# A change to a kernel

A Trainium2 kernel in raw Bass. Each change is traced through the code before it is run; then its result is given, and at the end why.

## The inputs

From the reference program:

~~~python
D_MODEL = 1024
BATCH = 1
SEQ = 512
DEPTH = 2
GDN_HEADS = 4
GDN_DK = 128
GDN_DV = 128
GDN_CHUNK = 64
CONV_K = 4
MLA_HEADS = 8
MLA_Q_LORA = 384
MLA_KV_LORA = 256
MLA_NOPE = 128
MLA_ROPE = 64
MLA_DV = 128
ROPE_THETA = 10000.0
Q_BLOCK = 128
LRU_WIDTH = 512
LRU_BLOCKS = 8
LRU_BW = LRU_WIDTH // LRU_BLOCKS
RG_C = 8.0
RMS_EPS = 1e-6
L2_EPS = 1e-6
GDN_WIDTH = GDN_HEADS * GDN_DV
MLA_WIDTH = MLA_HEADS * MLA_DV
MIX_WIDTH = GDN_WIDTH + MLA_WIDTH + LRU_WIDTH
MLA_QK = MLA_NOPE + MLA_ROPE
IN_SPLITS = (GDN_HEADS * GDN_DK, GDN_HEADS * GDN_DK, GDN_WIDTH, GDN_HEADS, GDN_HEADS, GDN_WIDTH,
             MLA_Q_LORA, MLA_KV_LORA, MLA_ROPE, MLA_WIDTH,
             LRU_WIDTH, LRU_WIDTH)
IN_WIDTH = sum(IN_SPLITS)
DEPTH_2 = 1
GRID_W = 64
CTX_LEN = 256
HEAD_DIM = 64
A_HEADS = 4
R_HEADS = 4
R_DK = 64
R_DV = 128
A_QK = A_HEADS * 2 * HEAD_DIM
A_V = A_HEADS * 2 * HEAD_DIM
R_QK = R_HEADS * R_DK
R_V = R_HEADS * R_DV
D_IN = 2 * A_QK + A_V + 2 * R_QK + 2 * R_V
def setup_inputs(seed=0):
    out = dict(first_inputs(seed))
    for name, value in second_inputs(seed + 1).items():
        if name != "x":
            out[name + "_2"] = value
    return out
def setup_inputs(seed=0):
    import zlib
    import numpy as np
    out = dict(_drawn_inputs(seed))
    spreads = {}
    factors = {'gdn_out_norm': 3.857,
     'mla_q_norm': 8.0,
     'mla_kv_norm': 8.0,
     'lru_b_r': 26.781,
     'lru_b_i': 20.252,
     'lambda_q2_2': 3.178,
     'lambda_k2_2': 8.0,
     'ret_norm_g_2': 3.54,
     'dattn_norm_g_2': 2.95}
    for name, (base, spread) in spreads.items():
        noise = np.random.default_rng([zlib.crc32(name.encode()), seed]).standard_normal(out[name].shape)
        drawn = base * np.exp(spread * noise) if base else spread * noise
        out[name] = __import__('jax').numpy.asarray(drawn.astype(out[name].dtype))
    for name, factor in factors.items():
        out[name] = (out[name] * factor).astype(out[name].dtype)
    return out
~~~

## The kernel

This version passes the check below. Parts that the changes do not touch are left out, as marked.

~~~python
import math
from contextlib import ExitStack
import numpy as np
import concourse.bass as bass
from concourse import mybir
P = 128
S = 512
D = 1024
KD = D // P
L = 2
CH = S // P
GH = 4
MH = 8
QL, KVL = 3, 2
LW = 4
NMIX = 16
# ... lines 17 to 27 left out
K0, Q0, V0, GZ0, LX0, LZ0, MQ0, MKV0, MKR, MZ0, NPROJ = 0, 4, 8, 12, 16, 20, 24, 27, 29, 30, 38
UQ0, UK0, UV0, NSTREAM = 38, 50, 58, 66
# ... lines 30 to 34 left out
K_ID, K_TRI, K_BIG, K_BIGT, K_PERM, K_COS, K_SIN, K_ONE, K_EPS, K_MHALF, NCONST = (
    0, 128, 256, 384, 512, 640, 1152, 1664, 1665, 1666, 1666 + 16)
def slots_of(plan):
    at, n = {}, 0
    for st in plan:
        if st[0] == "ada":
            at[st] = n
            n += 1
        elif st[0] == "proj":
            i = st[1]
            if i < UQ0:
                at[st] = n
                n += 1
            else:
                group, first = (2, UQ0) if i < UK0 else (4, UK0) if i < UV0 else (CH, UV0)
                if (i - first) % group == 0:
                    n += 1
                at[st] = n - 1
    return at, n
def layer_plan():
    rest = iter(range(NPROJ))
    plan = [("norm",), ("gates",), ("ada", 0)]
    def fill(n=1):
        plan.extend(("proj", next(rest)) for _ in range(n))
    fill(2)
    plan.append(("decay",))
    fill(2)
    plan.append(("l2sum", 0))
    fill()
    plan.append(("l2row", 0))
    fill(3)
    plan.append(("l2sum", 1))
    fill()
    plan.append(("l2row", 1))
    fill(4)
    for c in range(CH):
        plan.append(("prep", c))
        fill()
        plan.append(("first", c))
    for li in range(1, LEVELS + 1):
        plan += [("u", li, 0), ("u", li, 1)]
        fill()
        plan += [("x", li, 0), ("x", li, 1)]
    plan += [("wn", c) for c in range(CH)]
    for c in range(CH):
        plan.append(("value", c))
        fill()
        plan.append(("state", c))
        fill()
        plan.append(("gdnout", c))
    plan.append(("latsum",))
    plan.append(("lrugate", 0))
    plan.append(("lrugate", 1))
    fill()
    plan += [("latrow",), ("lrugate", 2), ("lrugate", 3)]
    plan += [("proj", i) for i in rest]
    spread, ada = [], iter(range(1, ADA_LAYER))
    for n, st in enumerate(plan):
        spread.append(st)
        if n >= 3 and st[0] in ("proj", "l2sum", "l2row", "prep", "decay") and not ("u", 1, 0) in spread:
            t = next(ada, None)
            if t is not None:
                spread.append(("ada", t))
# ... lines 98 to 105 stand in the diff
        plan.append(("proj", t))
        if t - UK0 < 4:
            plan.append(("rope", t - UK0))
    return plan
PLAN = layer_plan()
SLOT_AT, SLOT_OUT = slots_of(PLAN)
NSLOT = SLOT_OUT + 2 * KD
# ... lines 113 to 117 left out
def first_block(nc, stream, cols, gates_w, lru_w, mk, bf, xT, CST, cond, mod):
    ctx = ExitStack()
    with ctx:
        def sb(name, shape, dt=F32):
            return ctx.enter_context(nc.sbuf_tensor(name, shape, dt))
        def sem(name):
            return ctx.enter_context(nc.semaphore(name))
        bank = [ctx.enter_context(nc.psum_tensor(f"bank{i}", [P, 512], F32)) for i in range(8)]
        bank4 = [b[:].rearrange("p (h t) -> p h t", h=4) for b in bank]
        hT = sb("hT", [P, KD, S])
        mixed = sb("mixed", [P, NMIX, S])
# ... lines 129 to 133 left out
        wlru = sb("wlru", [P, LW, 2, P])
        arena = sb("arena", [P, 21 * 1024])
        lruu = sb("lruu", [P, LW, S])
# ... lines 137 to 148 left out
        lr = part(12, 4).rearrange("p (j t) -> p j t", j=LW)
        li_ = part(16, 4).rearrange("p (j t) -> p j t", j=LW)
        la = part(20, 4).rearrange("p (j t) -> p j t", j=LW)
        lm = part(24, 4).rearrange("p (j t) -> p j t", j=LW)
# ... lines 153 to 170 left out
        cpar, npar = small(456, 4), small(460, 4)
# ... lines 172 to 179 left out
        ident = CST[:, K_ID:K_ID + P]
# ... lines 181 to 183 left out
        s = {n: sem(n) for n in (
            "small_in squared norm_sum norm_sqrt norm_rec norm_row h_ready gates_mm soft_v soft_a "
            "decay_mm decay_v decay_a proj_mm conv_step silu_done evict_a square_done l2_sum l2_sqrt l2_rec "
            "l2_row l2_done prep_mm prep_v first_mm inv_v u_mm u_sb x_mm wn_mm wn_sb vn_mm vn_sb state_mm "
            "state_v osq_a osum_v opow_p on_v ot_mm gdn_done ada_mm ada_v lat_sq lat_sum lat_sqrt lat_rec lat_row lat_done "
            "lru_mm lru_sig lru_a lru_v rope_mm rope_v s_mm max_v exp_a soft2_v t_mm pt_v pt_a pv_mm mla_done out_mm x_done "
# ... lines 190 to 192 left out
        def proj_emptied(eng, i):
            if i < NPROJ and on_dve(i):
                eng.wait_ge(s["conv_step"], 4 * (count_before(i, True) + 1))
            elif i < GZ0:
                raise AssertionError
            else:
                eng.wait_ge(s["evict_a"], i - count_before(min(i, NPROJ), True) + 1)
# ... lines 200 to 204 left out
        ROPE_AT = {a[0]: n for n, a in enumerate([st[1:] for st in PLAN if st[0] == "rope"])}
        def rope_src(j):
            return MKR if j == 4 else UQ0 + 8 + j
        def evict_n(i):
            return i - count_before(min(i, NPROJ), True) + 1
# ... lines 210 to 216 left out
        with nc.Fori(0, L) as layer:
            with nc.Block() as block:
# ... lines 219 to 235 left out
                def _(pe):
# ... lines 237 to 245 left out
                    def row_of(dst, colv):
                        return mm(dst, colv.to_broadcast([P, P]), ident, start=True, stop=True)
# ... lines 248 to 266 left out
                    def proj(i):
# ... lines 268 to 277 left out
                        elif i < UK0:
                            t = i - UQ0
# ... lines 280 to 287 left out
                        elif i < UV0:
# ... lines 289 to 307 left out
                        if used:
                            owed.append(i)
                    def ada(t):
# ... lines 311 to 319 left out
                        owed.append(t)
# ... lines 321 to 328 left out
                    def l2sum(g):
# ... lines 330 to 333 left out
                        for h in range(GH):
                            for c in range(CH):
                                o = 32 + g * 16 + c * 4 + h
                                last = mm(bank[2][:, o:o + 1], mixed[:, 4 + 4 * g + h, c * P:(c + 1) * P], one,
# ... lines 338 to 350 left out
                    def prep(c):
# ... lines 352 to 363 left out
                        for h in range(GH):
                            last = nc.tensor.transpose(bank4[4][:, h, :], kT[:, c, h, :], ident)
                        last.then_inc(s["prep_mm"], 1)
                        for h in range(GH):
                            last = nc.tensor.transpose(bank4[5][:, h, :], vT[:, c, h, :], ident)
                        last.then_inc(s["prep_mm"], 1)
                    def first(c):
# ... lines 371 to 373 left out
                        for h in range(GH):
                            last = nc.tensor.transpose(bank4[6][:, h, :], nA[:, c, h, :], ident)
# ... lines 376 to 412 left out
                    def value(c):
# ... lines 414 to 422 left out
                    def state(c):
# ... lines 424 to 435 left out
                    def gdnout(c):
# ... lines 437 to 439 left out
                        for h in range(GH):
                            last = nc.tensor.transpose(bank4[7][:, h, :], on[:, h, :], ident)
                        last.then_inc(s["ot_mm"], 1)
                    def latsum():
# ... lines 444 to 449 left out
                        last.then_inc(s["lat_sum"], 1)
                    def latrow():
# ... lines 452 to 457 left out
                    def lrugate(j):
# ... lines 459 to 461 left out
                        else:
                            pe.wait_ge(s["lru_sig"], 2 * j)
                        for g in range(2):
                            mm(bank[3 + g][:], wlru[:, j, g, :], lruu[:, j, :], start=True, stop=True).then_inc(s["lru_mm"], 1)
                    def rope(j):
                        pe.wait_ge(s["evict_a"], evict_n(rope_src(j)))
# ... lines 468 to 473 left out
                    def scores(n):
# ... lines 475 to 477 left out
                        if n == 0:
                            pe.wait_ge(s["evict_a"], evict_n(NSTREAM - 1))
                            pe.wait_ge(s["rope_v"], 15)
                            pe.wait_ge(s["lru_sig"], 8)
# ... lines 482 to 488 left out
                    def turn(n):
# ... lines 490 to 493 left out
                        for k in range(q + 1):
                            last = nc.tensor.transpose(bank4[4 + n % 2][:, k, :], Pr[:, n % 3, k * P:(k + 1) * P], ident)
# ... lines 496 to 506 left out
                    def out(o):
                        if o >= 2:
                            pe.wait_ge(s["x_done"], o - 1)
                        if o == 0:
                            pe.wait_ge(s["mla_done"], MH)
                            pe.wait_ge(s["gdn_done"], CH)
                            pe.wait_ge(s["lru_v"], 24)
                        for half in range(2):
                            w = slot(SLOT_OUT + 2 * o + half)
                            for k in range(8):
                                last = mm(bank[o % 2][:], w[:, k * P:(k + 1) * P], mixed[:, half * 8 + k, :],
# ... lines 518 to 521 left out
                            owed.append(o)
                    do = {"norm": norm, "gates": gates, "proj": proj, "decay": decay, "l2sum": l2sum, "l2row": l2row,
                          "ada": ada, "prep": prep, "first": first, "u": u, "x": x_, "wn": wn, "value": value, "state": state,
                          "gdnout": gdnout, "latsum": latsum, "latrow": latrow, "lrugate": lrugate, "rope": rope}
# ... lines 526 to 538 left out
                def _(act):
                    af = nc.scalar.activation
                    def norm():
                        for k in range(KD):
# ... lines 543 to 547 left out
                            af(hT[:, k, :], xT[:, k, :], ACT.Square).then_inc(s["squared"], 1)
                        act.wait_ge(s["norm_sqrt"], 1)
                        af(hs, hs, ACT.Sqrt, bias=epsc, scale=1.0 / D).then_inc(s["norm_sqrt"], 1)
                    def gates():
                        act.wait_ge(s["soft_v"], 1)
                        gb = bank[7][:, 64:96].rearrange("p (c n) -> p c n", c=CH)
                        af(eb.rearrange("p (c n) -> p c n", c=CH), gb[:, :, 0:4], ACT.Exp, scale=-1.0).then_inc(s["soft_a"], 1)
                        af(ealog, col[:, C_ALOG:C_ALOG + 4], ACT.Exp).then_inc(s["soft_a"], 1)
                        act.wait_ge(s["soft_v"], 3)
                        af(e1, az, ACT.Exp, scale=-1.0).then_inc(s["soft_a"], 1)
                        act.wait_ge(s["soft_v"], 4)
                        af(ln1, w1, ACT.Ln).then_inc(s["soft_a"], 1)
                    def decay():
                        for c in range(CH):
                            act.wait_ge(s["decay_mm"], 2 + c)
                            af(X[:, c], bank4[3 + c], ACT.Exp).then_inc(s["decay_a"], 1)
                        act.wait_ge(s["decay_v"], 6)
                        af(egl, gl, ACT.Exp).then_inc(s["decay_a"], 1)
                        af(egc, gcc, ACT.Exp).then_inc(s["decay_a"], 1)
                        af(ekd, kdx, ACT.Exp).then_inc(s["decay_a"], 1)
                        for c in range(CH):
# ... lines 569 to 571 left out
                            af(nA[:, c], nA[:, c], ACT.Exp, scale=-1.0).then_inc(s["decay_a"], 1)
                            af(at[:, c], at[:, c], ACT.Exp).then_inc(s["decay_a"], 1)
                    def proj(i):
                        b = bank[i % 2]
                        if i < GZ0:
# ... lines 577 to 580 left out
                            if i < V0:
                                act.wait_ge(s["silu_done"], i + 1)
                                af(mixed[:, 4 + i, :].rearrange("p (c t) -> p c t", c=CH), dst, ACT.Square
# ... lines 584 to 588 left out
                        if GZ0 <= i < LX0:
                            af(mixed[:, i - GZ0, :], b[:], ACT.Silu).then_inc(s["evict_a"], 1)
                        elif LZ0 <= i < MQ0:
                            af(mixed[:, 12 + i - LZ0, :], b[:], ACT.Silu).then_inc(s["evict_a"], 1)
                        elif MQ0 <= i < MKR:
                            af(lat[:, i - MQ0, :], b[:], ACT.Copy).then_inc(s["evict_a"], 1)
                        elif i == MKR:
                            af(kpe[:], b[:], ACT.Copy).then_inc(s["evict_a"], 1)
                        elif i < NPROJ:
                            if i == MZ0:
                                act.wait_ge(s["l2_sum"], 2)
# ... lines 600 to 607 stand in the diff
                                dst = qpe[:, i - UQ0 - 8, :]
                            elif i < UV0:
                                dst = kn[:, i - UK0, :]
                            else:
                                half, c = divmod(i - UV0, CH)
                                dst = vtok[:, c, half * 512:(half + 1) * 512]
                            af(dst, b[:], ACT.Copy).then_inc(s["evict_a"], 1)
                    def l2sum(g):
                        act.wait_ge(s["l2_sum"], g + 1)
                        af(nrm[:, g * 16:g * 16 + 16], bank[2][:, 32 + g * 16:48 + g * 16], ACT.Sqrt, bias=epsc
# ... lines 618 to 628 left out
                    def value(c):
# ... lines 630 to 633 left out
                    def state(c):
# ... lines 635 to 640 left out
                    def latsum():
                        for k in range(QL + KVL):
                            act.wait_ge(s["evict_a"], evict_n(MQ0 + k))
# ... lines 644 to 646 left out
                        act.wait_ge(s["lat_sqrt"], 2)
                        af(ls, ls, ACT.Sqrt, bias=epsc).then_inc(s["lat_sqrt"], 1)
                    def lrugate(j):
                        for g in range(2):
                            act.wait_ge(s["lru_mm"], 2 * j + g + 1)
                            cb = (C_BR, C_BI)[g] + j
                            if j == 0 and g == 0:
# ... lines 654 to 670 stand in the diff
                    sc = float((128 + 64) ** -0.5)
                    for n in range(len(ATT) + 2):
                        if n < len(ATT):
                            h, q = ATT[n]
                            nk = (q + 1) * P
                            act.wait_ge(s["max_v"], 2 * (n + 1))
                            if n >= 3:
                                act.wait_ge(s["t_mm"], n - 2)
                            af(Pr[:, n % 3, 0:nk], bank[2 + n % 2][:, 0:nk], ACT.Exp, bias=mx[:, n % 4:n % 4 + 1], scale=sc,
# ... lines 680 to 688 left out
                def _(dve):
                    v = nc.vector
                    n_of = {}
                    def step(name, ins, wait=False):
                        n_of[name] = n_of.get(name, 0) + 1
                        ins.then_inc(s[name], 1)
                        if wait:
                            dve.wait_ge(s[name], n_of[name])
                    def norm():
                        for k in range(0, KD, 2):
# ... lines 699 to 702 left out
                            v.tensor_tensor(hT[:, k, :], xT[:, k, :], xT[:, k, :], ALU.mult).then_inc(s["squared"], 1)
# ... lines 704 to 709 left out
                        for k in range(KD):
                            v.scalar_tensor_tensor(hT[:, k, :], xT[:, k, :], col[:, C_GAIN + k:C_GAIN + k + 1], bank[2][:],
                                                   ALU.mult, ALU.mult).then_inc(s["h_ready"], 1)
                    def gates():
# ... lines 714 to 733 left out
                        step("soft_v", v.tensor_scalar(cpar, sp[:, 16:20], -8.0, None, ALU.mult))
                        step("soft_v", v.tensor_scalar(npar, sp[:, 16:20], 8.0, None, ALU.mult))
# ... lines 736 to 755 left out
                    def proj(i):
# ... lines 757 to 767 left out
                        else:
                            j = i - LX0
                            dst = lruu[:, j, :]
# ... lines 771 to 795 left out
                    def prep(c):
# ... lines 797 to 810 left out
                        idb = ident.unsqueeze(1).to_broadcast([P, GH, P])
# ... lines 812 to 819 left out
                    def x_(li, pair):
# ... lines 821 to 827 left out
                        dve.wait_ge(s["inv_v"], n_of["inv_v"])
# ... lines 829 to 832 left out
                    def state(c):
# ... lines 834 to 836 left out
                        if c < CH - 1:
# ... lines 838 to 845 left out
                            dve.wait_ge(s["state_v"], n_of["state_v"])
# ... lines 847 to 850 left out
                    def gdnout(c):
                        dve.wait_ge(s["ot_mm"], c + 1)
                        if c == 0:
                            dve.wait_ge(s["evict_a"], evict_n(LX0 - 1))
                        m4 = mixed[:, 0:4, c * P:(c + 1) * P]
                        v.scalar_tensor_tensor(m4, bank4[7], col[:, C_ON:C_ON + 1], m4, ALU.mult, ALU.mult
                                               ).then_inc(s["gdn_done"], 1)
                    def latsum():
                        dve.wait_ge(s["lat_sum"], 1)
                        b = bank[5][:, 0:20].rearrange("p (k c) -> p c k", c=CH)
                        v.tensor_reduce(ls[:, 0:4], b[:, :, 0:3], AX, ALU.add).then_inc(s["lat_sum"], 1)
                        v.tensor_reduce(ls[:, 4:8], b[:, :, 3:5], AX, ALU.add).then_inc(s["lat_sum"], 1)
                        dve.wait_ge(s["lat_sum"], 3)
                        v.tensor_scalar(ls[:, 0:4], ls[:, 0:4], 1.0 / (QL * P), None, ALU.mult).then_inc(s["lat_sqrt"], 1)
                        v.tensor_scalar(ls[:, 4:8], ls[:, 4:8], 1.0 / (KVL * P), None, ALU.mult).then_inc(s["lat_sqrt"], 1)
                        dve.wait_ge(s["lat_sqrt"], 3)
                        v.reciprocal(lrr, ls).then_inc(s["lat_rec"], 1)
                    def latrow():
                        for k in range(QL + KVL):
                            g = k // QL
                            dve.wait_ge(s["lat_row"], g + 1)
# ... lines 872 to 892 stand in the diff
                        step("rope_v", v.tensor_tensor(t, t, CST[:, K_COS:K_COS + S], ALU.mult))
                        step("rope_v", v.tensor_tensor(ropet[:, 0, :], bank[7][:], CST[:, K_SIN:K_SIN + S], ALU.mult), True)
# ... lines 895 to 901 stand in the diff
                    sc = float((128 + 64) ** -0.5)
                    for n in range(len(ATT) + 3):
                        if n < len(ATT):
                            h, q = ATT[n]
                            nk = (q + 1) * P
                            dve.wait_ge(s["s_mm"], n + 1)
                            mc = mx[:, n % 4:n % 4 + 1]
# ... lines 909 to 926 left out
                        if n >= 3 and ATT[n - 3][1] == 3:
                            h = ATT[n - 3][0]
                            dve.wait_ge(s["pv_mm"], h + 1)
                            if h == 0:
                                dve.wait_ge(s["evict_a"], evict_n(NPROJ - 1))
                            v.tensor_tensor(mixed[:, 4 + h, :], mixed[:, 4 + h, :], bank[6 + h % 2][:], ALU.mult
                                            ).then_inc(s["mla_done"], 1)
                    for o in range(KD):
                        dve.wait_ge(s["out_mm"], 2 * (o + 1))
                        v.tensor_tensor(xT[:, o, :], xT[:, o, :], bank[o % 2][:], ALU.add).then_inc(s["x_done"], 1)
# ... lines 937 to 953 left out
AH = 4
# ... lines 955 to 960 left out
EW2 = 2 * D
# ... lines 962 to 972 left out
def proj2_units():
    units = []
    for slot in range(DK0, DV0):
        units.append((slot, NC_, S))
        if slot < DQ0 or RK0 <= slot < RQ0:
            units.append((slot, 0, NC_))
    return units
UNITS = proj2_units()
def norm_helpers(nc, s, bank, epsc, one, ident, hs, hr, width):
    mm = nc.tensor.matmul
    def pe_part(pe, n, sq, chunks, row):
# ... lines 984 to 989 left out
        for c in range(chunks):
            last = mm(bank[row][:, c * P:(c + 1) * P], hr[:, c:c + 1].to_broadcast([P, P]), ident, start=True, stop=True)
        last.then_inc(s["norm_row"], 1)
    def act_part(act, n, src, sq, chunks):
# ... lines 994 to 997 left out
        nc.scalar.activation(hs[:, 0:chunks], hs[:, 0:chunks], ACT.Sqrt, bias=epsc, scale=1.0 / width
# ... lines 999 to 1011 left out
def second_mixer(nc, stream2, ctx_in, cols2, const2, xT, CST, mod, hT, h2rows):
    ctx = ExitStack()
    with ctx:
        def sb(name, shape, dt=F32):
            return ctx.enter_context(nc.sbuf_tensor(name, shape, dt))
        def sem(name):
            return ctx.enter_context(nc.semaphore(name))
        ps = ctx.enter_context(nc.psum_tensor("ps2", [P, 8, 512], F32))
        bank = [ps[:, i, :] for i in range(8)]
        bank4 = [b.rearrange("p (h t) -> p h t", h=4) for b in bank]
        h2T = hT[:, :, NC_:NT]
        mixed = sb("mixed2", [P, 2 * AH, S])
# ... lines 1024 to 1057 left out
        ident = CST[:, K_ID:K_ID + P]
# ... lines 1059 to 1061 left out
        s = {n: sem("b_" + n) for n in (
            "small_in ctx_in squared norm_sum norm_sqrt norm_rec norm_row x_ready mods h_scaled h_ready soft_v soft_a "
            "table_v table_a fc_v proj_mm evict_a evict_v dv_mm rope_mm rope_v s_mm max_v exp_a mix_v t_mm at_a pv_mm "
# ... lines 1065 to 1067 left out
        pe_norm, act_norm, dve_norm = norm_helpers(nc, s, bank, epsc, one, ident, hs, hr, D)
        XT = lambda k: xT[:, k, :]
# ... lines 1070 to 1080 left out
        def rope_unit(n):
            kind, t = ROPES[n]
            slot = {"k": DK0, "q": DQ0, "rk": RK0, "rq": RQ0}[kind] + t
            return next(u for u, (sl, a, _) in enumerate(UNITS) if sl == slot and a == NC_)
        UP = len(UNITS)
        DVU, RVU = UP, UP + KT
        def rope(pe, n):
# ... lines 1088 to 1092 left out
        def wait_evicted(eng, u):
            eng.wait_ge(s["evict_a"], u + 1)
# ... lines 1095 to 1099 left out
        with nc.Block() as block:
            @block.sync
            def _(sp_):
# ... lines 1103 to 1114 left out
                for c in range(CH):
                    sp_.wait_ge(s["turn_v"], c + 1)
                    sp_.wait_ge(s["turn_a"], c + 1)
                    sp_.dma_start(h2rows[c * P:(c + 1) * P, :], mixed[:, 2 * c:2 * c + 2, :].rearrange("p a n -> p (a n)")
# ... lines 1119 to 1121 left out
            def _(pe):
# ... lines 1123 to 1135 left out
                for u, (sl, a, n) in enumerate(UNITS):
# ... lines 1137 to 1145 left out
                    if u + 1 == UP or UNITS[u + 1][0] != sl:
                        held.append(sl)
                    for n_r in range(len(ROPES)):
                        if rope_unit(n_r) == u - 1:
                            rope(pe, n_r)
                for n_r in range(len(ROPES)):
                    if rope_unit(n_r) >= UP - 1:
                        rope(pe, n_r)
# ... lines 1154 to 1231 left out
                for h in range(2 * AH):
# ... lines 1233 to 1236 left out
                    for c in range(CH):
                        last = mm(bank[2 + h % 2][:, c * P:(c + 1) * P], rnn[:, 4 * h + c:4 * h + c + 1].to_broadcast([P, P]),
                                  ident, start=True, stop=True)
# ... lines 1240 to 1263 left out
            def _(act):
# ... lines 1265 to 1277 left out
                af(e1, az, ACT.Exp, scale=-1.0).then_inc(s["soft_a"], 1)
# ... lines 1279 to 1281 left out
                af(lamp, lamp, ACT.Exp).then_inc(s["soft_a"], 1)
                def evict(u):
# ... lines 1284 to 1286 left out
                    if sl < DQ0:
                        af(dk[:, sl - DK0, a:a + n], src, ACT.Copy).then_inc(s["evict_a"], 1)
                    elif sl < RK0:
                        af(dq[:, sl - DQ0, :], src, ACT.Copy).then_inc(s["evict_a"], 1)
                    elif sl < RQ0:
                        af(rk[:, sl - RK0, a:a + n], src, ACT.Copy).then_inc(s["evict_a"], 1)
                    elif sl < RG0:
                        af(rq[:, sl - RQ0, :], src, ACT.Copy).then_inc(s["evict_a"], 1)
                    else:
                        af(mixed[:, AH + sl - RG0, :], src, ACT.Silu).then_inc(s["evict_a"], 1)
                for u in range(UP):
                    evict(u)
                for h in range(AH):
                    for d in range(2):
                        i = 2 * h + d
                        act.wait_ge(s["table_v"], 3 * h + d + 1)
                        af(tmp[:, d, :], tmp[:, d, :], ACT.Exp).then_inc(s["table_a"], 1)
                    act.wait_ge(s["table_v"], 3 * (h + 1))
                    for d in range(2):
                        af((tmp[:, 0, 0:FC], tmp[:, 1, 0:FC])[d], dist[:, (Z_CF, Z_CB)[d] - ZO:(Z_CF, Z_CB)[d] - ZO + FC],
                           ACT.Exp, scale=lg[:, 4 * d + h:4 * d + h + 1]).then_inc(s["table_a"], 1)
# ... lines 1308 to 1330 left out
                af(ssn, bank[7][:, 0:32], ACT.Sqrt, bias=epsc, scale=1.0 / P).then_inc(s["hsum_a"], 1)
# ... lines 1332 to 1335 left out
                for c in range(CH):
                    act.wait_ge(s["turn_mm"], 2 * c + 2)
                    af(mixed[:, 2 * c + 1, :], bank[3], ACT.Copy).then_inc(s["turn_a"], 1)
            @block.vector
            def _(dve):
                v = nc.vector
                n_of = {}
                def step(name, ins, wait=False):
                    n_of[name] = n_of.get(name, 0) + 1
                    ins.then_inc(s[name], 1)
                    if wait:
                        dve.wait_ge(s[name], n_of[name])
# ... lines 1348 to 1445 left out
                for h in range(2 * AH):
                    dve.wait_ge(s["hrow_mm"], h + 1)
                    if h < AH:
                        step("head_v", v.scalar_tensor_tensor(mixed[:, h, :], mixed[:, h, :], dn, bank[2 + h % 2], ALU.mult,
                                                              ALU.mult))
                    else:
                        step("head_v", v.scalar_tensor_tensor(dq[:, h - AH, :], dq[:, h - AH, :], col[:, B_RN:B_RN + 1],
                                                              bank[2 + h % 2], ALU.mult, ALU.mult), True)
                        step("head_v", v.tensor_tensor(mixed[:, h, :], mixed[:, h, :], dq[:, h - AH, :], ALU.mult))
                for o in range(KD):
                    dve.wait_ge(s["out_mm"], o + 1)
                    step("x_done", v.scalar_tensor_tensor(xT[:, o, :], bank[o % 2], mod[:, 16 + o, 0:1], xT[:, o, :], ALU.mult,
# ... lines 1458 to 1462 left out
                for c in range(CH):
                    dve.wait_ge(s["turn_mm"], 2 * c + 1)
                    step("turn_v", v.tensor_copy(mixed[:, 2 * c, :], bank[2]))
# ... lines 1466 to 1472 left out
def experts(nc, stream2, route, router_w, cols2, up_w, down_w, xT, CST, mod, hT, h2rows, rows, out):
    ctx = ExitStack()
    with ctx:
        def sb(name, shape, dt=F32):
            return ctx.enter_context(nc.sbuf_tensor(name, shape, dt))
        def sem(name):
            return ctx.enter_context(nc.semaphore("c_" + name))
        ps = ctx.enter_context(nc.psum_tensor("ps3", [P, 8, 512], F32))
        bank = [ps[:, i, :] for i in range(8)]
        bank4 = [b.rearrange("p (h t) -> p h t", h=4) for b in bank]
# ... lines 1483 to 1512 left out
        xb = sb("xb", [P, UN, D])
# ... lines 1514 to 1517 left out
        y = sb("y", [P, 2, D])
        gs = y[:, 1, :].rearrange("p (t n) -> p t n", t=2)
        hs, hr = sb("hs3", [P, 4]), sb("hr3", [P, 4])
        ident = CST[:, K_ID:K_ID + P]
# ... lines 1522 to 1524 left out
        s = {n: sem(n) for n in (
            "cpy_v may_gather may_scatter small_in shared_in logit_mm sig_a route_v pos_mm row_mm shup_mm shsil_a shg_v shdn_mm shx_v xb_v "
            "cur_v hot_v info_mm idx_v xt_mm xt_a xt_v up_mm sil_a g_v gt_mm gt_a dn_mm y_a y_v "
            "acc_mm accx_v squared norm_sum norm_sqrt norm_rec norm_row fin_v out_done").split()}
# ... lines 1529 to 1534 left out
        def yt(c):
            return weights[:].rearrange("p a n -> p (a n)")[:, (c % 3) * TOPK * D:(c % 3 + 1) * TOPK * D]
        pe_norm, act_norm, dve_norm = norm_helpers(nc, s, bank, epsc, one, ident, hs, hr, D)
        XT = lambda k: xT[:, k, :]
# ... lines 1539 to 1542 left out
        with nc.Block() as block:
            @block.sync
            def _(sp):
# ... lines 1546 to 1568 left out
                for c in range(CH):
                    if c >= 3:
                        sp.wait_ge(s["acc_mm"], KD * (c - 2))
                    sp.dma_start(yt(c), rows[c * P * TOPK:(c + 1) * P * TOPK, :].rearrange("(p k) n -> p (k n)", k=TOPK)
# ... lines 1573 to 1581 left out
            def _(pe):
# ... lines 1583 to 1603 left out
                for o in range(KD):
# ... lines 1605 to 1608 left out
                    if o == 1:
                        pe.wait_ge(s["route_v"], N_EXPERT)
                        mm(bank[0][0:1, 0:P], ej[:], ident, start=True, stop=True).then_inc(s["row_mm"], 1)
# ... lines 1612 to 1623 left out
                def turn(i, u):
# ... lines 1625 to 1628 left out
                    for k in range(KD):
                        last = nc.tensor.transpose(bank4[1 + k // 4][:, k % 4, :], xb[:, u % UN, k * P:(k + 1) * P], ident)
# ... lines 1631 to 1643 left out
                def turn_g(i, u):
# ... lines 1645 to 1648 left out
                    for k in range(2):
                        last = nc.tensor.transpose(bank4[5][:, k, :], g[:, b, k * P:(k + 1) * P], ident)
                    last.then_inc(s["gt_mm"], 1)
                def down(i, u):
# ... lines 1653 to 1658 left out
                    for half in range(2):
                        for k in range(2):
                            last = mm(bank[6 + half], gT[:, b, k, :], wdn[:, u % UN, k * D + half * 512:k * D + half * 512 + 512],
# ... lines 1662 to 1683 left out
                up(last_i, UN - 1)
                turn_g(last_i, UN - 2)
                down(last_i, UN - 2)
                turn_g(last_i, UN - 1)
                down(last_i, UN - 1)
                for c in range(CH):
                    pe.wait_ge(rows_in[c], 16)
# ... lines 1691 to 1701 stand in the diff
            @block.scalar
            def _(act):
                af = nc.scalar.activation
                act.wait_ge(s["logit_mm"], 1)
                af(scores[:].rearrange("p c e -> p (c e)"), bank[0][:, 0:CH * NE], ACT.Sigmoid).then_inc(s["sig_a"], 1)
                for t in range(2):
                    act.wait_ge(s["shup_mm"], t + 1)
# ... lines 1709 to 1786 left out
            def _(dve):
                v = nc.vector
                n_of = {}
                def step(name, ins, wait=False):
                    n_of[name] = n_of.get(name, 0) + 1
                    ins.then_inc(s[name], 1)
                    if wait:
                        dve.wait_ge(s[name], n_of[name])
# ... lines 1795 to 1828 left out
                assert n_of["route_v"] == N_MASK, n_of["route_v"]
# ... lines 1830 to 1851 left out
                assert n_of["route_v"] == N_EXPERT, n_of["route_v"]
# ... lines 1853 to 1865 left out
                assert n_of["route_v"] == N_ROUTE, n_of["route_v"]
                for o in range(KD):
                    dve.wait_ge(s["shdn_mm"], o + 1)
                    step("shx_v", v.scalar_tensor_tensor(xT[:, o, :], bank[5 + o % 2], mod[:, 40 + o, 0:1], xT[:, o, :],
# ... lines 1870 to 1932 left out
                blocks(0, (1, 2))
                with dve.Fori(0, last_i) as i:
                    blocks(i, LOOP)
                gate(last_i, UN - 1)
                yev(last_i, UN - 2)
                yev(last_i, UN - 1)
                for c in range(CH):
# ... lines 1940 to 1946 stand in the diff
                for k in range(KD):
                    step("fin_v", v.scalar_tensor_tensor(h2T[:, k, :], XT(k), fn[:, k:k + 1], bank[3], ALU.mult, ALU.mult))
        nc.all_engine_barrier()
def tiled(w, cols):
    part = w[:, cols]
    n = part.shape[0] // P
    return np.ascontiguousarray(part.reshape(n, P, -1).transpose(1, 0, 2)).reshape(P, -1)
def span(a, n=P):
    return list(range(a, a + n))
def first_stream(i, l):
# ... lines 1957 to 1961 left out
    slots.append(tiled(w_in, span(at["mkr"], 64) * 2))
# ... lines 1963 to 1965 left out
    for t in range(6):
        slots.append(np.concatenate([uq[2 * t], uq[2 * t + 1], np.zeros((P, SLOT - 768), w_uq.dtype)], axis=1))
    uk = [tiled(w_ukv, span(256 * h)) for h in range(8)]
    slots += [np.concatenate(uk[4 * t:4 * t + 4], axis=1) for t in range(2)]
    for half in range(2):
        slots.append(tiled(w_ukv, sum((span(256 * (4 * half + h) + 128) for h in range(4)), [])))
    for o in range(8):
        for half in range(2):
            slots.append(tiled(w_out[1024 * half:1024 * half + 1024], span(P * o)))
    ada = [tiled(i["ada_w_2"][0], span(P * t)) for t in range(l * ADA_LAYER, (l + 1) * ADA_LAYER)]
    own = iter(slots)
    ordered = []
    for st in PLAN:
        if st[0] == "ada":
            ordered.append(ada[st[1]])
        elif st[0] == "proj" and SLOT_AT[st] == len(ordered):
            ordered.append(next(own))
# ... lines 1983 to 1995 left out
def lru_blocks(i, l):
    out = np.zeros((P, LW, 2, P), np.float32)
    for g, name in enumerate(("lru_w_r", "lru_w_i")):
        w = i[name][l]
        for j in range(LW):
# ... lines 2001 to 2058 left out
def expert_weights(i):
    w1, w3, w2 = (i[n][0] for n in ("exp_w1_2", "exp_w3_2", "exp_w2_2"))
    up = np.concatenate([w1, w3], axis=2).reshape(NE, KD, P, 2 * DE).transpose(0, 2, 1, 3).reshape(NE, P, EW)
    down = w2.reshape(NE, 2, P, D).transpose(0, 2, 1, 3).reshape(NE, P, EW2)
# ... lines 2063 to 2102 left out
def build(nc, x, ctx_in, cond_in, stream, cols, gates_w, lru_w, const, masks, stream2, cols2, const2, route, router_w,
          up_w, down_w, out):
    h2rows = nc.dram_tensor("h2rows", [S, D], F32, kind="Internal").ap()
    rows = nc.dram_tensor("expert_rows", [S * TOPK, D], F32, kind="Internal").ap()
    with ExitStack() as outer:
        xT = outer.enter_context(nc.sbuf_tensor("xT", [P, KD, S], F32))
        CST = outer.enter_context(nc.sbuf_tensor("CST", [P, NCONST], F32))
        mod = outer.enter_context(nc.sbuf_tensor("mod", [P, NADA, 2], F32))
        start_in = outer.enter_context(nc.semaphore("start_in"))
        with ExitStack() as first:
# ... lines 2113 to 2118 left out
            with nc.Block() as block:
                @block.sync
                def _(sp):
                    sp.dma_start(cond_raw[:].rearrange("p k n -> p (k n)"), cond_in).then_inc(start_in, 16)
                    sp.dma_start(xT[:].rearrange("p k n -> p (k n)"), x).then_inc(start_in, 16)
# ... lines 2124 to 2137 left out
            first_block(nc, stream, cols, gates_w, lru_w, mk, bf, xT, CST, cond, mod)
        hT = outer.enter_context(nc.sbuf_tensor("hT2", [P, KD, NT], F32))
        second_mixer(nc, stream2, ctx_in, cols2, const2, xT, CST, mod, hT, h2rows)
        experts(nc, stream2, route, router_w, cols2, up_w, down_w, xT, CST, mod, hT, h2rows, rows, out)
def by_channels(a):
    return np.ascontiguousarray(a.T.reshape(KD, P, -1).transpose(1, 0, 2)).reshape(P, -1)
def kernel(**inputs):
    import concourse.bacc as bacc
    from concourse.bass_utils import run_bass_kernel_spmd
    i = {name: np.asarray(value) for name, value in inputs.items()}
# ... lines 2148 to 2173 left out
    return np.ascontiguousarray(got.reshape(P, KD, S).transpose(2, 1, 0).reshape(1, S, D))
~~~

## The check

Each version is built for the chip and then run in the instruction-level simulator with its race detector on. The run must end, and the outputs must be finite and agree with the reference within bounds. A version can fail by a data race, a semaphore race, a deadlock, NaN or inf, wrong values, a read of memory that it has not written, or a refusal by the build. The simulator fills memory that was never written with NaN and refuses most reads of bytes that still belong to an earlier tile.

## Change 1, to the kernel above

~~~diff
--- before.py
+++ after.py
@@ -98,8 +98,9 @@
     assert next(ada, None) is None
     spread.insert(spread.index(("u", 1, 0)), ("adaout",))
     plan = spread
-    plan.append(("lruscan",))
+    scan = iter([("lrudecay", j) for j in range(LW)] + [("lruscan", j) for j in range(LW)])
     for t in range(UQ0, UQ0 + 12):
+        plan += [st for st in (next(scan, None),) if st]
         plan.append(("proj", t))
     plan.append(("rope", 4))
     for t in range(UK0, NSTREAM):
@@ -600,8 +601,9 @@
                             af(mixed[:, 4 + i - MZ0, :], b[:], ACT.Silu).then_inc(s["evict_a"], 1)
                         else:
                             if i == UQ0:
+                                act.wait_ge(s["lat_sum"], 1)
+                            if i == UQ0 + 8:
                                 act.wait_ge(s["lru_v"], 24)
-                                act.wait_ge(s["lat_sum"], 1)
                             if i < UQ0 + 8:
                                 dst = qn[:, i - UQ0, :]
                             elif i < UK0:
@@ -654,17 +656,16 @@
                                 act.wait_ge(s["state_mm"], 7)
                             af((lr, li_)[g][:, j, :], bank[3 + g][:], ACT.Sigmoid, bias=col[:, cb:cb + 1]
                                ).then_inc(s["lru_sig"], 1)
-                    def lruscan():
-                        for j in range(LW):
-                            act.wait_ge(s["lru_sig"], 2 * j + 1)
-                            af(la[:, j, :], lr[:, j, :], ACT.Exp, scale=cpar[:, j:j + 1]).then_inc(s["lru_a"], 1)
-                            act.wait_ge(s["lru_sig"], 8)
-                            af(lr[:, j, :], lr[:, j, :], ACT.Tanh, scale=npar[:, j:j + 1]).then_inc(s["lru_a"], 1)
-                        for j in range(LW):
-                            act.wait_ge(s["lru_v"], 3 * (j + 1))
-                            af(lm[:, j, :], lm[:, j, :], ACT.Sqrt).then_inc(s["lru_a"], 1)
+                    def lrudecay(j):
+                        act.wait_ge(s["lru_sig"], 2 * j + 1)
+                        af(la[:, j, :], lr[:, j, :], ACT.Exp, scale=cpar[:, j:j + 1]).then_inc(s["lru_a"], 1)
+                        act.wait_ge(s["lru_sig"], 8)
+                        af(lr[:, j, :], lr[:, j, :], ACT.Tanh, scale=npar[:, j:j + 1]).then_inc(s["lru_a"], 1)
+                    def lruscan(j):
+                        act.wait_ge(s["lru_v"], 3 * (j + 1))
+                        af(lm[:, j, :], lm[:, j, :], ACT.Sqrt).then_inc(s["lru_a"], 1)
                     do = {"norm": norm, "gates": gates, "proj": proj, "decay": decay, "l2sum": l2sum, "u": u, "wn": wn,
-                          "value": value, "state": state, "latsum": latsum, "lrugate": lrugate, "lruscan": lruscan}
+                          "value": value, "state": state, "latsum": latsum, "lrugate": lrugate, "lrudecay": lrudecay, "lruscan": lruscan}
                     for name, *args in PLAN:
                         if name in do:
                             do[name](*args)
@@ -872,21 +873,19 @@
                             c = C_QN + k if g == 0 else C_KVN + k - QL
                             v.scalar_tensor_tensor(lat[:, k, :], lat[:, k, :], col[:, c:c + 1], bank[6 + g][:], ALU.mult,
                                                    ALU.mult).then_inc(s["lat_done"], 1)
-                    def lruscan():
-                        for j in range(LW):
-                            dve.wait_ge(s["lru_a"], 2 * j + 2)
-                            step("lru_v", v.tensor_tensor(lm[:, j, :], la[:, j, :], la[:, j, :], ALU.mult), True)
-                            step("lru_v", v.scalar_tensor_tensor(lm[:, j, :], lm[:, j, :], 1.0, lr[:, j, :], ALU.add, ALU.mult))
-                            step("lru_v", v.tensor_tensor(li_[:, j, :], li_[:, j, :], lruu[:, j, :], ALU.mult), True)
-                        for j in range(LW):
-                            dve.wait_ge(s["lru_a"], 8 + j + 1)
-                            step("lru_v", v.tensor_tensor(li_[:, j, :], li_[:, j, :], lm[:, j, :], ALU.mult), True)
-                            step("lru_v", v.tensor_tensor_scan(lruu[:, j, :], la[:, j, :], li_[:, j, :], 0.0, ALU.mult,
-                                                               ALU.add), True)
-                            if j == 0:
-                                dve.wait_ge(s["evict_a"], evict_n(MQ0 - 1))
-                            step("lru_v", v.tensor_tensor(mixed[:, 12 + j, :], mixed[:, 12 + j, :], lruu[:, j, :], ALU.mult))
-                        dve.wait_ge(s["lru_v"], n_of["lru_v"])
+                    def lrudecay(j):
+                        dve.wait_ge(s["lru_a"], 2 * j + 2)
+                        step("lru_v", v.tensor_tensor(lm[:, j, :], la[:, j, :], la[:, j, :], ALU.mult), True)
+                        step("lru_v", v.scalar_tensor_tensor(lm[:, j, :], lm[:, j, :], 1.0, lr[:, j, :], ALU.add, ALU.mult))
+                        step("lru_v", v.tensor_tensor(li_[:, j, :], li_[:, j, :], lruu[:, j, :], ALU.mult), True)
+                    def lruscan(j):
+                        dve.wait_ge(s["lru_a"], 8 + j + 1)
+                        step("lru_v", v.tensor_tensor(li_[:, j, :], li_[:, j, :], lm[:, j, :], ALU.mult), True)
+                        step("lru_v", v.tensor_tensor_scan(lruu[:, j, :], la[:, j, :], li_[:, j, :], 0.0, ALU.mult,
+                                                           ALU.add), True)
+                        if j == 0:
+                            dve.wait_ge(s["evict_a"], evict_n(MQ0 - 1))
+                        step("lru_v", v.tensor_tensor(mixed[:, 12 + j, :], mixed[:, 12 + j, :], lruu[:, j, :], ALU.mult), True)
                     def rope(j):
                         t = kpe[:] if j == 4 else qpe[:, j, :]
                         dve.wait_ge(s["rope_mm"], ROPE_AT[j] + 1)
@@ -895,7 +894,7 @@
                         step("rope_v", v.tensor_tensor(t, t, ropet[:, 0, :], ALU.add), True)
                     do = {"norm": norm, "gates": gates, "proj": proj, "decay": decay, "l2sum": l2sum, "l2row": l2row,
                           "adaout": adaout, "prep": prep, "first": first, "x": x_, "state": state, "gdnout": gdnout, "latsum": latsum,
-                          "latrow": latrow, "lruscan": lruscan, "rope": rope}
+                          "latrow": latrow, "lrudecay": lrudecay, "lruscan": lruscan, "rope": rope}
                     for name, *args in PLAN:
                         if name in do:
                             do[name](*args)
@@ -1691,11 +1690,11 @@
                     if c == 0:
                         pe.wait_ge(s["xt_a"], n * UN)
                         pe.wait_ge(s["xt_v"], n * UN)
-                    else:
-                        pe.wait_ge(s["accx_v"], KD * c)
+                    elif c >= 2:
+                        pe.wait_ge(s["accx_v"], KD * (c - 1))
                     for k in range(KD):
                         for m in range(TOPK):
-                            last = mm(bank4[1 + k // 4][:, k % 4, :], yt(c)[:, m * D + k * P:m * D + (k + 1) * P], ident,
+                            last = mm(bank4[1 + 4 * (c % 2) + k // 4][:, k % 4, :], yt(c)[:, m * D + k * P:m * D + (k + 1) * P], ident,
                                       start=(m == 0), stop=(m == TOPK - 1))
                         last.then_inc(s["acc_mm"], 1)
                 pe_norm(pe, 0, XS, CH, 3)
@@ -1940,7 +1939,7 @@
                     for k in range(KD):
                         if k % 4 == 0:
                             dve.wait_ge(s["acc_mm"], KD * c + k + 4)
-                        step("accx_v", v.scalar_tensor_tensor(xT[:, k, c * P:(c + 1) * P], bank4[1 + k // 4][:, k % 4, :],
+                        step("accx_v", v.scalar_tensor_tensor(xT[:, k, c * P:(c + 1) * P], bank4[1 + 4 * (c % 2) + k // 4][:, k % 4, :],
                                                               mod[:, 40 + k, 0:1], xT[:, k, c * P:(c + 1) * P], ALU.mult,
                                                               ALU.add), c == CH - 1 and k == KD - 1)
                 dve_norm(dve, 0, XT, XS, CH)
~~~

### Trace

1. Hunks, in order.
   - Plan: `("lruscan",)` becomes eight stages, `lrudecay` 0..3 then `lruscan` 0..3, one before each of proj 38..45.
   - ACT proj: `lru_v` 24 moves from i=38 (`UQ0`) to i=46 (`UQ0 + 8`); `lat_sum` 1 stays at 38. Buffers are `qn`, and behind the moved wait `qpe`, `kn`, `vtok`.
   - ACT and DVE LRU bodies are split by j: `la`, `lr`, `lm`, `li_`, `lruu`, `mixed[12..15]`; semaphores `lru_a`, `lru_v`. Both `do` tables gain a name.
   - Experts PE: odd chunks go to banks 5 and 6; the `accx_v` wait becomes 8(c-1) for c>=2.
   - Experts DVE: reads the same alternating banks.

2. Plan order: lrudecay0, proj38, lrudecay1, 39, lrudecay2, 40, lrudecay3, 41, lruscan0, 42, lruscan1, 43, lruscan2, 44, lruscan3, 45, then 46..49 with no extra stage because `next(scan, None)` gives None. `[st for st in (next(...),) if st]` yields one tuple or nothing. `slots_of` counts only "ada" and "proj", whose order is unchanged, so the weight slots keep their numbers. `ROPE_AT` filters "rope" only. The PE table never held `lruscan`, so PE already skips names that it does not know.

3. Do the `lru_a` counts still match? ACT lrudecay(j) increments twice: after j=0 it is 2, after j=1 it is 4, after j=3 it is 8. DVE lrudecay(j) waits `2 * j + 2`: 2, 4, 6, 8. ACT lruscan(j) adds one each, 9..12; DVE lruscan(j) waits `8 + j + 1`. All four decays precede scan 0 in the plan, so no Sqrt increment can stand in for a decay increment. The numbers agree.

4. `lru_v`: each DVE decay adds 3, giving 12; each scan adds 3, giving 24. ACT lruscan(j) waits `3 * (j + 1)`, that is 3, 6, 9, 12, all from decays. ACT's wait counts DVE's third decay step, which comes after the `lm` steps on DVE, so `lm` is written before ACT runs Sqrt in place. For j=2 the wait is 9, reached after `lm[:, 2]` and `li_[:, 2]`. Every increment comes from DVE, in order.

5. The removed closing `dve.wait_ge(s["lru_v"], n_of["lru_v"])`: the last step of each scan now has `True`, so it waits at 15, 18, 21, 24. Inside a scan, product, recurrence and gating are each followed by a wait. That covers the Trainium skill's warning that the drain does not make a same-engine read-after-write safe.

6. Can the interleaving close a cycle? ACT lrudecay(1) stands behind the eviction of proj 38, which needs PE's matmul. PE needs the normalised `lat`, which DVE makes in `latrow`, ahead of lrudecay(0) in the plan. DVE lrudecay(1) waits for ACT, and ACT only for PE. ACT lruscan(0) waits for 3, which DVE reaches from decay 0. At i=46 ACT waits for `lru_v` 24: its own Sqrt 3 came before proj 45, so `lru_a` 12 is reached, and DVE finishes scan 3. `evict_n(MQ0 - 1)` was met long before. The wait for `lru_sig` 8 in `lrudecay` is on gates earlier in ACT's own queue. No cycle appears.

7. What did the moved wait protect? Evictions 38..45 now write `qn` while DVE may be reading or writing `lr`, `li_`, `la`, `lm`. Those are `part(12, 4)`, `part(16, 4)`, `part(20, 4)`, `part(24, 4)`. The place of `qn` in the arena is left out. A layout with `qn` clear of parts 12..27 is consistent with the boundary `i < UQ0 + 8`, but the printed lines do not prove it. `qpe`, `kn` and `vtok` are written only from i=46 onward, behind 24.

8. Does `qn` lose an order against older DVE reads of GDN buffers? ACT evicts 38 after PE's matmul, and that matmul consumes `lat` written by DVE's `latrow`, after every `gdnout` and `state` in the plan. PE's wait line is left out, but PE never used `lru_v` for proj 38, so it must have its own order on `lat`. The removed wait is thus not the only chain to older DVE work. PE's reads of older arena data precede that matmul, and the Trainium skill states that matmuls start and complete in program order. The squares that PE sums in `latsum` are covered by the retained `lat_sum` 1.

9. The readers `mixed[:, 12 + j, :]` and PE's `out`, which waits for `lru_v` 24, see the same final value. ACT Pr, scores and ropes all lie after the stages in question. Proj alternates banks 0 and 1; the LRU work at this point touches no PSUM.

10. Experts banks: c=0 uses 1+0 and 1+1, banks 1 and 2; c=1 uses 5 and 6; c=2 banks 1 and 2; c=3 banks 5 and 6. The largest index, 6, is inside the eight views. PE and DVE use the identical expression.

11. c=1 now has no `accx_v` wait. Are banks 5 and 6 free? Bank 5 was last written by `turn_g(last_i, UN - 1)` and emptied into `gT`, which the final `down` reads; that matmul cannot be right without waiting for the evacuation, and PE runs it before the chunk loop. Bank 6 was last written by `down(last_i, UN - 1)` and emptied to `y`, which is scattered to `rows`. Chunk 1 starts only after `pe.wait_ge(rows_in[c], 16)`, the arrival of rows read back from `rows`. Any token may go to any expert, so those reads must follow the last scatter, and the scatter must follow the evacuation. The waits of the scatter itself are left out. The chain does not rest on the removed wait.

12. Reuse: c=2 waits for `accx_v` 8, when DVE has read all eight groups of c=0 in banks 1 and 2. c=3 waits for 16, after c=1 in 5 and 6. DVE waits at k=0 for 8c+4 and at k=4 for 8c+8: for c=1 that is 12 and 16. With 12, bank 5 is complete while PE writes bank 6; with 16, PE has moved on to bank 1 or is waiting. At c=0, k=4, DVE reads bank 2 while PE may write bank 5. No bank has two engines at once.

13. Does `start=(m == 0)` hurt a neighbour? It clears the bits of the whole bank, but the groups of one bank run one after another: k=0 finishes its last m before k=1 starts. Cleared bits leave the data, so finished columns survive.

14. The `yt` slots: SP still waits for `acc_mm` 8 before refilling slot 0 for c=3, after chunk 0's reads. `pe_norm` on bank 3 needs squares of `xT`, which the final `accx_v` step with its wait precedes. DVE's `xT` columns are disjoint per c.

15. Weighing: counts, order and banks close on printed lines. The riskiest new access is the `qn` write at 38..45 beside the LRU scan; the boundary at `UQ0 + 8` and the retained `lat_sum` wait suggest that it is clear, with the arena layout unseen. The forecast is that the version should pass; if not, a data race on `qn` would come first.

Verdict before the run: it passes the check (chance of passing: 84 in 100).

### Result

The version passed the check.

## Why change 1 passed

A near version deadlocked:

~~~text
DeadlockException: Deadlock detected!
simulate(): machine quiescent with 8 timeline(s) still parked — deadlock:
  Core 0: DVE waits for ACT, ACT waits for DVE.
  The program has branches, so an instruction said to be still to come may never run.
  Core 0: DVE is stuck at I-3265 (TensorTensor, kernel.py:877): lru_a (Sem153) is 2 and must be >= 4. ACT I-2536 (Activation, kernel.py:660) adds 1 on each pass of its loop, and ACT is stuck in that loop at I-2541; 11 more instructions would add to it.
[cut]
~~~

From that version to this one:

~~~diff
--- before.py
+++ after.py
@@ -602,6 +602,7 @@
                         else:
                             if i == UQ0:
+                                act.wait_ge(s["lat_sum"], 1)
+                            if i == UQ0 + 8:
                                 act.wait_ge(s["lru_v"], 24)
-                                act.wait_ge(s["lat_sum"], 1)
                             if i < UQ0 + 8:
                                 dst = qn[:, i - UQ0, :]
~~~

The easiest place to break was the new interleaving: `lrudecay` and `lruscan` stages now stand between projections 38 to 45, while ACT still needs `lru_v` 24 before some of its later evictions, which presumably reuse LRU storage (the arena layout is not printed). That count comes only from DVE, whose later LRU stages need ACT.

In this version ACT waits `act.wait_ge(s["lru_v"], 24)` under `if i == UQ0 + 8:`, at projection 46. By then ACT has issued all eight decay activations and four square roots, so `lru_a` can reach 12 and DVE can reach 12 + 12 = 24.

The near version kept that wait at `if i == UQ0:`, projection 38. Only `lrudecay(0)` comes before it, so ACT has given `lru_a` 2. DVE's `lrudecay(1)` waits `2 * j + 2` = 4, with `lru_v` at 3. The message shows DVE's side of this, `lru_a` "is 2 and must be >= 4", and says that "ACT waits for DVE". ACT's I-2541 is likely the wait or the eviction of projection 38; the printed part of the message does not describe it.

In the starting kernel the whole `lruscan` stood before projection 38, so 24 was reachable there. The rule comes from the code and the message: a wait may not precede, on its own queue, the work that its count depends on.

The trace in hindsight. The forecast was right. Step 6 decided it: at i=46 ACT's "own Sqrt 3 came before proj 45, so `lru_a` 12 is reached". Steps 3 and 4 supply the counts, and these recount correctly: 8 then 12 for `lru_a`, 12 then 24 for `lru_v`.

Step 7 rested on the unprinted place of `qn`, step 8 on PE's unprinted wait for `lat`, and step 11 on the unprinted waits of the last evacuation and scatter. The pass shows no race reported at those places in the simulator; nothing on a chip was run.

To carry over. When one stage is split and interleaved with another engine's work, recount each wait at its place in the new order: every increment it needs must be reachable without instructions queued behind that wait.
